# A change to a kernel

A Trainium2 kernel in raw Bass. Each change is traced through the code before it is run; then its result is given, and at the end why.

## The inputs

From the reference program:

~~~python
D_MODEL = 1024
BATCH = 1
SEQ = 128
DEPTH = 2
DEC_BATCH = 1
DEC_SEQ = 256
PAST_LEN = 128
GRID_W = 64
CHUNK = 128
Q_BLOCK = 128
EPS = 1e-6
H_SSD = 8
P_SSD = 64
D_SSD = H_SSD * P_SSD
G_SSD = 2
N_SSD = 64
CONV_W = 5
CONV_DIM = D_SSD + 2 * G_SSD * N_SSD
SSD_PROJ = D_SSD + CONV_DIM + 2 * H_SSD
H_RET = 4
DK_RET = 64
DV_RET = 64
D_RET = H_RET * DV_RET
RET_PROJ = 2 * H_RET * DK_RET + 2 * H_RET * DV_RET
H_MLA = 4
Q_RANK = 256
KV_RANK = 128
NOPE_DIM = 64
ROPE_DIM = 32
V_DIM = 64
D_MLA = H_MLA * V_DIM
MLA_PROJ = Q_RANK + KV_RANK + ROPE_DIM
ROPE_BASE = 10000.0
D_MIX = D_SSD + D_RET + D_MLA
D_IN = SSD_PROJ + RET_PROJ + MLA_PROJ
D_FF = -(-8 * D_MODEL // (3 * 256)) * 256
kernel_name = 'hybrid_ssd_retention_mla_diffusion_step'
~~~

The reference program's inputs, by name, type and shape:

~~~text
x_prompt: float32 [1, 128, 1024]
x_sample: float32 [1, 256, 1024]
c: float32 [1, 1024]
state_ssd: float32 [1, 2, 2, 8, 64, 64]
state_ret: float32 [1, 2, 2, 4, 64, 64]
cache_mla_ckv: float32 [1, 2, 128, 128]
cache_mla_krope: float32 [1, 2, 128, 32]
c_ctx: float32 [1024]
w_ada: float32 [2, 1024, 6144]
b_ada: float32 [2, 6144]
norm1_w: float32 [2, 1024]
w_in: float32 [2, 1024, 2736]
ssd_conv_w: float32 [2, 5, 768]
ssd_conv_b: float32 [2, 768]
ssd_dt_bias: float32 [2, 2, 8]
ssd_A_log: float32 [2, 2, 8]
ssd_D: float32 [2, 8]
ssd_norm_w: float32 [2, 512]
ret_decay_logit: float32 [2, 2, 4]
ret_gn_w: float32 [2, 256]
mla_q_norm_w: float32 [2, 256]
mla_w_uq: float32 [2, 256, 384]
mla_kv_norm_w: float32 [2, 128]
mla_w_ukv: float32 [2, 128, 512]
w_out: float32 [2, 1024, 1024]
norm2_w: float32 [2, 1024]
ffn_w1: float32 [2, 1024, 5632]
ffn_w2: float32 [2, 2816, 1024]
final_norm_w: float32 [1024]
~~~

## The kernel

This version passes the check below. Parts that the changes do not touch are left out, as marked.

~~~python
from contextlib import ExitStack
import numpy as np
import concourse.bass as bass
# ... lines 4 to 9 stand in the diff
P = 128
D = 1024
KD = D // P
DEPTH = 2
CTX, LAT = 128, 256
T = CTX + LAT
NCH = T // P
EPS = 1e-6
HS, HSG, NS = 8, 4, 64
HR, HM = 4, 4
RANKQ, RANKKV, ROPE, NOPE = 256, 128, 32, 64
# ... lines 21 to 27 left out
CS = (0, 132, 260)
# ... lines 29 to 38 left out
def ada_order():
    turns = [(0, 1)]
    for layer in range(DEPTH):
        first = 6 * layer
        turns += [(first + 2,), (first + 3, first + 4)] + [(p,) for p in range(first + 5, min(first + 8, 6 * DEPTH))]
    return [(p, k) for turn in turns for k in range(KD) for p in turn]
assert DEPTH == 2
def columns(*widths):
    return np.concatenate([[0], np.cumsum(widths)]).tolist()
# ... lines 48 to 57 stand in the diff
def program(nc, x_d, const_d, small_d, win_d, wdt_d, wout_d, wf1_d, wf2_d, wada_d, y_d, sssd_d, sret_d, ckv_d, kr_d):
    with ExitStack() as ctx:
        def sb(name, shape, dt=F32, stack=ctx):
            return stack.enter_context(nc.sbuf_tensor(name, shape, dt))
        def sem(name):
            return ctx.enter_context(nc.semaphore(name))
# ... lines 64 to 79 left out
        zeroed = sem("zeroed")
        cond_ready = sem("cond_ready")
        fact1 = sem("fact1")
# ... lines 83 to 88 stand in the diff
        gsq_ready = sem("gsq_ready")
        ms_ready = sem("ms_ready")
        ln_ready = sem("ln_ready")
# ... lines 92 to 99 left out
        v_ready = sem("v_ready")
# ... lines 101 to 106 left out
        cum_ready = sem("cum_ready")
# ... lines 108 to 111 left out
        st_ps = sem("st_ps")
        ssd_state = sem("ssd_state")
        score_ps = sem("score_ps")
        stm_ready = sem("stm_ready")
        row_ps = sem("row_ps")
        ec_ready = sem("ec_ready")
        qsc_ready = sem("qsc_ready")
# ... lines 119 to 125 stand in the diff
        ssd_gated = sem("ssd_gated")
        rexp_ready = sem("rexp_ready")
        rmat_ready = sem("rmat_ready")
        kv_ps = sem("kv_ps")
        kv_ready = sem("kv_ready")
        rvt_ready = sem("rvt_ready")
# ... lines 132 to 179 left out
        small = sb("small", [P, SMALLW])
        const = sb("const", [P, CONSTW])
        cond = sb("cond", [P, KD, CW])
# ... lines 183 to 188 stand in the diff
        with ExitStack() as region:
            hid_hi, hid_lo = (sb(n, [P, KF, T], F32R, region) for n in ("hid_hi", "hid_lo"))
        with ExitStack() as region:
            sq = sb("sq", [P, KD, T], F32, region)
            adaf = sb("adaf", [P, 3, 4, D], F32, region)
        with ExitStack() as region:
            u = sb("u", [P, 16, T], F32, region)
# ... lines 196 to 208 stand in the diff
            att = sb("att", [P, 4, NATT], F32, region)
            ter = sb("ter", [P, 2, HR], F32, region)
            cdr = sb("cdr", [P, 4], F32, region)
# ... lines 212 to 224 stand in the diff
            rq = [upad[:, 2 * d:2 * d + 2, 2:2 + CTX] for d in range(2)]
            kvt, qr = xt, ew[:, :, 0:2, :]
            rp = ew[:, :, 2:4, :]
            vtr = [stm[:, b].rearrange("p g i -> p (g i)") for b in range(2)]
            ry, ry2 = (xt[:].rearrange("p c n -> p (c n)")[:, b * 2 * T:(b + 1) * 2 * T]
                       .rearrange("p (m t) -> p m t", m=2) for b in range(2))
            with ExitStack() as part:
                kh = sb("kh", [P, HM, 512], F32, part)
                sb("attention_gap", [P, 6 * CONVT + NCH * 512 - HM * 512], F32, part)
                ck = sb("ck", [P, 512], F32, part)
                kr = sb("kr", [P, 512], F32, part)
                vm = sb("vm", [P, 4, 256], F32, part)
# ... lines 237 to 242 stand in the diff
            return small[:, k:k + n]
        def spread(ap, n, shape):
            return ap.unsqueeze(len(shape)).to_broadcast([P, *shape[1:], n])
        def over(ap, n):
            return ap.unsqueeze(1).to_broadcast([ap.shape[0], n, ap.shape[1]])
        ident, ones = cc(K_ID), cc(K_ONE)
        tri = (cc(K_U), cc(K_L))
        after = (cc(K_SL), cc(K_SU))
# ... lines 251 to 260 left out
        def _(sp):
            def load_ada(p, k, w=1):
                for half in range(w):
                    b = k * w + half
                    sp.wait_ge(ada_used, p * KD + b + 1)
                    sp.dma_start(adas[:, b % 4, :], wada_d[p * KD + b]).then_inc(ada_in[b % 4], 16)
            def load_w(L, n, j, dst, src):
                sp.wait_ge(w_split, L * NB + n + 1)
                sp.dma_start(dst, src).then_inc(stage_in[j], 16)
            sp.dma_start(const[:], const_d).then_inc(const_in, 16)
            sp.dma_start(x[:], x_d).then_inc(x_in, 16)
            with sp.Fori(0, DEPTH) as L:
                load_w(L, 0, 0, stage[:, 0, 0:P], wdt_d[L])
                load_w(L, 1, 1, stage[:, 1, :], win_d[L * (N_WIN - 1)])
                sp.wait_ge(rstd_ready, L * RSTD + 1)
                sp.dma_start(small[:], small_d[L]).then_inc(small_in, 16)
                for n in range(2, N_WIN):
                    load_w(L, n, n % 2, stage[:, n % 2, :], win_d[L * (N_WIN - 1) + (n - 1)])
# ... lines 279 to 285 stand in the diff
                for k in range(KD):
                    load_ada(L * 6 + 3, k, 2)
                sp.wait_ge(ret_state, L * 4 + 2)
                sp.dma_start(sret_d[L], rout[:].rearrange("p a b c -> p (a b c)")).then_inc(stored, 16)
                sp.wait_ge(ck_ready, L * 3 + 3)
                sp.dma_start(ckv_d[L], ck[:, 0:CTX]).then_inc(stored, 16)
                sp.dma_start(kr_d[L], u[KR0:KR0 + ROPE, U_KR, 0:CTX]).then_inc(stored, 16)
# ... lines 293 to 301 left out
                with sp.Fori(0, 3 - L * 2) as t:
                    i, p, turn = beside_ffn(L, t)
                    load_up(i)
                    sp.wait_ge(rstd_ready, L * RSTD + 7)
# ... lines 306 to 312 left out
            for k in range(0, KD, 2):
                sp.wait_ge(y_ready, k + 2)
                sp.dma_start(y_d[:, k:k + 2, :], sq[:, k:k + 2, :]).then_inc(stored, 16)
            sp.wait_ge(stored, 16 * (4 * DEPTH + KD // 2))
        @block.tensor
        def _(pe):
            mm, tp = nc.tensor.matmul, nc.tensor.transpose
# ... lines 320 to 365 left out
            with pe.Fori(0, DEPTH) as L:
# ... lines 367 to 388 left out
                for c in range(NCH):
                    last = tp(ps[:, 5, c * 16:c * 16 + 16], nt[0:16, 0, c * P:c * P + P], const[0:16, K_ID:K_ID + 16])
                last.then_inc(dt_tr, 1)
                win_block(3)
                pe.wait_ge(loga_ready, L * 2 + 2)
                for d in range(2):
# ... lines 395 to 407 stand in the diff
                    last.then_inc(tr_ps, 1)
                turn_values(0, 6)
                turn_values(1, 7)
                for c in range(NCH):
                    last = tp(ps[:, 5, P + c * P:P + c * P + P], v[:, 4, CS[c]:CS[c] + P], ident)
# ... lines 413 to 415 left out
                win_block(5)
                pe.wait_ge(tr_ready, L * 4 + 4)
# ... lines 418 to 427 stand in the diff
                        rows = slice(g * 64, g * 64 + 64)
                        if q:
                            pe.wait_ge(stm_ready, L * 12 + 2 * q)
                        mm(ps[:, 7, 0:P], v[rows, 4, CS[c]:CS[c] + P], v[rows, 5, CS[c]:CS[c] + P],
                           start=True, stop=True).then_inc(score_ps, 1)
# ... lines 433 to 451 stand in the diff
                                    last = tp(ps[:, 5 + cr, t * P:t * P + P], u[:, U_RK + t, cr * P:cr * P + P], ident)
                                last.then_inc(kv_ps, 1)
                        if q == 0:
# ... lines 455 to 486 stand in the diff
                    for r in range(HR):
                        o = (r % 2) * 64
                        last = mm(ps[o:o + 64, 5 + s % 2, (r // 2) * 64:(r // 2) * 64 + 64],
                                  kvt[:, c, r * 64:r * 64 + 64], vtr[s % 2][:, r * 64:r * 64 + 64], start=True, stop=True)
# ... lines 491 to 496 left out
                for c in range(NCH):
                    if c:
                        pe.wait_ge(rprob_ready, L * 3 + c)
                    for r in range(HR):
                        rows = slice((r % 2) * 64, (r % 2) * 64 + 64)
# ... lines 502 to 512 left out
                    for r in range(HR):
                        rows = slice((r % 2) * 64, (r % 2) * 64 + 64)
# ... lines 515 to 517 left out
                        if c:
                            for d in range(2):
                                if (c, d) in ((1, 0), (2, 1)):
                                    st = small[rows, C_H0R + d * 128 + m * 64:C_H0R + d * 128 + m * 64 + 64]
                                else:
                                    st = hr[rows, d, m, :]
# ... lines 524 to 527 left out
                mm(ps[hrow, 5, 0:LAT], perm, u[hrow, U_KR, CTX:T], start=True, stop=True).then_inc(krot_ps, 1)
# ... lines 529 to 685 left out
        def _(act):
            f = nc.scalar.activation
            def split_hi(L, n, j, width=BLK):
                act.wait_ge(w_used, L * NB + n + 1)
                act.wait_ge(stage_in[j], in_stage(L, n))
                f(whi[:, j, 0:width], stage[:, j, 0:width], ACT.Copy).then_inc(w_hi, 1)
# ... lines 692 to 696 left out
            def split_hi_at(L, i, k, j, width=BLK):
                act.wait_ge(w_used, L * NB + i * 2 + (k + 1))
                act.wait_ge(stage_in[j], in_stage(L, (i, k)))
                f(whi[:, j, 0:width], stage[:, j, 0:width], ACT.Copy).then_inc(w_hi, 1)
            def rstd(val, src, width, inv):
# ... lines 702 to 706 left out
                f(y, y, ACT.Exp, scale=-0.5).then_inc(y0_ready, 1)
            def square(k):
                f(sq[:, k, :], x[:, k, :], ACT.Square).then_inc(sq_ready, 1)
            def modulate(L, half):
                a, b = (8, 0) if half == 0 else (32, 24)
                act.wait_ge(fact1 if half == 0 else fact2, L * 2 + 2)
                for k in range(KD):
                    act.wait_ge(xn_ready, L * 16 + (half * KD + k + 1))
                    for st, t0, t1 in ((1, CTX, T), (0, 0, CTX))[:1 + k % 2]:
                        f(sq[:, k, t0:t1], sq[:, k, t0:t1], ACT.Identity, bias=modl[:, b + k, st:st + 1],
                          scale=modl[:, a + k, st:st + 1]).then_inc(h_whole, 1)
                    act.wait_ge(h_whole, L * 32 + half * 16 + 2 * k + 2)
                    f(h_hi[:, k, :], sq[:, k, :], ACT.Copy).then_inc(h_hi_ready, 1)
                    if half == 1 and k == 3:
                        split_hi(L, N_WIN + 5, 1)
                    if half == 0 and k == 3:
                        act.wait_ge(stage_in[0], in_stage(L, 2))
                        f(whi[:, 0, :], stage[:, 0, :], ACT.Copy).then_inc(w_hi, 1)
            def ffn_tile(L, i, j, width):
                act.wait_ge(w_used, L * NB + i * 2 + (j + N_WIN + N_WOUT + 3))
                act.wait_ge(hid_ready, L * N_F1 + i * 2 + (j + 1))
                f(ny[:, j, :], ps[:, 2 * j, 0:T], ACT.Silu).then_inc(silu_ready, 1)
                split_hi_at(L, i, N_WIN + N_WOUT + j + 2, j, width)
                act.wait_ge(hid_ready, L * N_F1 + i * 2 + (j + 3))
                f(hid_hi[:, bass.ds(i * 2 + j, 1), :], nt[:, j:j + 1, :], ACT.Copy).then_inc(hid_hi_ready, 1)
            def mix_high(L, k, src):
                if k < 6:
                    act.wait_ge(mix_src, L * 6 + k + 1)
                f(h_hi[:, k, :], src, ACT.Copy).then_inc(mix_hi, 1)
# ... lines 736 to 742 left out
            f(cond[:, :, 0:2], cc(K_COND, 2 * KD).rearrange("p (k s) -> p k s", s=2), ACT.Silu).then_inc(cond_ready, 1)
# ... lines 744 to 747 left out
            with act.Fori(0, DEPTH) as L:
                act.wait_ge(w_used, L * NB + 1)
                act.wait_ge(stage_in[0], in_stage(L, 0))
                f(dthi[:], stage[:, 0, 0:P], ACT.Copy).then_inc(w_hi, 1)
# ... lines 752 to 754 left out
                def silu_channels(t):
                    act.wait_ge(conv_ready, L * 6 + t + 1)
                    f(v[:, t, :], v[:, t, :], ACT.Silu, bias=sc(C_CB + t)).then_inc(v_ready, 1)
# ... lines 758 to 773 left out
                f(expa[:], sc(C_ALOG, 16), ACT.Exp).then_inc(exps_ready, 1)
# ... lines 775 to 777 left out
                f(sps[:], spp[:], ACT.Exp, scale=-1.0).then_inc(exps_ready, 1)
                win_out(3)
# ... lines 780 to 789 stand in the diff
                    f(xt[:, c, :], ps[:, 6 + c, :], ACT.Copy).then_inc(tr_ready, 1)
                act.wait_ge(tr_ps, L * 4 + 3)
                f(bt[:].rearrange("p c n -> p (c n)"), ps[:, 5, P:P + T], ACT.Copy).then_inc(tr_ready, 1)
                act.wait_ge(tr_ps, L * 4 + 4)
                f(xt[:, 2, :], ps[:, 0, :], ACT.Copy).then_inc(tr_ready, 1)
                win_out(5)
                for c in range(NCH):
# ... lines 797 to 815 stand in the diff
                                    f(rmt[d][:, r % 2, r // 2, :], cc((K_PF, K_PB)[d]), ACT.Exp,
                                      scale=lg[:, d * HR + r:d * HR + r + 1])
                                for m in range(2):
                                    f(rq[d][:, m, :], cc((K_IP, K_IB)[d]), ACT.Exp,
                                      scale=lg[:, 8 + 2 * m + d:9 + 2 * m + d])
                                f(ter[:, d, :], lg[:, d * HR:d * HR + HR], ACT.Exp, scale=cc(K_PC + d, 1))
                            f(cdr[:], lg[:, 8:12], ACT.Exp, scale=float(P)).then_inc(rexp_ready, 1)
# ... lines 823 to 828 left out
                f(ck[:, P:2 * P], sc(C_CKV, P), ACT.Copy).then_inc(ck_ready, 1)
                f(kr[rrow, 0:CTX], u[rrow, U_KR, 0:CTX], ACT.Copy).then_inc(kr_ready, 1)
                f(kr[rrow, CTX:2 * P], small[rrow, C_KR:C_KR + P], ACT.Copy).then_inc(kr_ready, 1)
# ... lines 832 to 840 left out
                for h in range(HM):
                    act.wait_ge(q_ps, L * HM + h + 1)
                    f(qh[0:96, h, :], ps[0:96, 2 + h % 2, 0:T], ACT.Copy).then_inc(q_taken, 1)
# ... lines 844 to 847 left out
                for h in range(HM):
                    act.wait_ge(k_ps, L * HM + h + 1)
                    f(kh[0:64, h, :], ps[0:64, 2 + h % 2, 0:512], ACT.Copy).then_inc(k_ready, 1)
                for kt in range(4):
                    act.wait_ge(vm_ps, L * 4 + kt + 1)
                    f(vm[:, kt, :], ps[:, 2 if kt % 2 else 7, 0:256], ACT.Copy).then_inc(vm_ready, 1)
                for i in range(NATT + 2):
# ... lines 855 to 861 left out
                    if i >= 2:
# ... lines 863 to 867 left out
                        f(pt[:, a % 2, 0:nk * P], ps[:, 2 + a % 2, 0:nk * P], ACT.Copy).then_inc(pt_ready, 1)
# ... lines 869 to 892 left out
                def down_split(i, m):
                    for j in range(2):
# ... lines 895 to 897 left out
                        f(whi[:, j, 0:F2BLK], stage[:, j, 0:F2BLK], ACT.Copy).then_inc(w_hi, 1)
# ... lines 899 to 917 left out
        def _(dve):
            steps = [0]
            tt, ts, stt = nc.vector.tensor_tensor, nc.vector.tensor_scalar, nc.vector.scalar_tensor_tensor
            def step(L, ins):
                steps[0] += 1
                ins.then_inc(dve_step, 1)
                dve.wait_ge(dve_step, (0 if L is None else L * DVE_STEPS) + steps[0])
# ... lines 925 to 944 left out
            def rstd(L, val, src, width, inv):
# ... lines 946 to 951 left out
                stt(n, t, 1.5, y, ALU.add, ALU.mult).then_inc(rstd_ready, 1)
                dve.wait_ge(rstd_ready, val + 1)
            def normed(L, half):
                def scaled(k):
                    tt(sq[:, k, :], x[:, k, :], nv[:, 0, :], ALU.mult).then_inc(xn_ready, 1)
# ... lines 957 to 959 left out
                for k in range(KD):
                    if k % 2 == 0:
                        dve.wait_ge(xn_ready, L * 16 + (half * KD + k + 1))
                        ts(sq[:, k, 0:CTX], sq[:, k, 0:CTX], modl[:, a + k, 0:1], modl[:, b + k, 0:1], ALU.mult,
                           ALU.add).then_inc(h_whole, 1)
                    if k + 2 < KD:
                        scaled(k + 2)
                    if k == KD - 1:
                        dve.wait_ge(w_split, L * NB + (2 if half == 0 else N_WIN + 5) + 3)
                    dve.wait_ge(h_hi_ready, L * 16 + (half * KD + k + 1))
                    tt(h_lo[:, k, :], sq[:, k, :], h_hi[:, k, :].bitcast(F32), ALU.subtract).then_inc(h_ready, 1)
            def mix_low(L, k, src):
                dve.wait_ge(mix_hi, L * KD + k + 1)
                tt(h_lo[:, k, :], src, h_hi[:, k, :].bitcast(F32), ALU.subtract).then_inc(mix_ready, 1)
# ... lines 974 to 979 left out
            def wout_residual(L, half, m, bank):
                if m % 4 == 3:
                    dve.wait_ge(w_used, L * NB + N_WIN + 2 * half + m // 4 + 3)
                else:
                    dve.wait_ge(wo_ps, L * 12 + half * 6 + m // 4 * 3 + m % 4 + 1)
# ... lines 985 to 995 left out
            dve.sem_inc(x_ready, 1)
            dve.sem_inc(mod_ready, 1)
# ... lines 998 to 1003 stand in the diff
                dve.wait_ge(w_hi, L * NB + 1)
                tt(dtlo[:], stage[:, 0, 0:P], dthi[:].bitcast(F32), ALU.subtract).then_inc(w_split, 1)
# ... lines 1006 to 1028 left out
                nc.vector.tensor_copy(nt[0:16, 0, :], ps[0:16, 0, 0:T]).then_inc(dt_taken, 1)
# ... lines 1030 to 1034 left out
                stt(spp[:], spx[:], -1.0, spx[:], ALU.mult, ALU.max).then_inc(abs_ready, 1)
                dve.wait_ge(exps_ready, L * 2 + 2)
                step(L, ts(spq[:], sps[:], 2.0, None, ALU.add))
                step(L, nc.vector.reciprocal(spq[:], spq[:]))
                step(L, tt(sps[:], sps[:], spq[:], ALU.mult))
                step(L, tt(spq[:], sps[:], sps[:], ALU.mult))
                step(L, ts(spp[:], spq[:], 1.0 / 15, None, ALU.mult))
                for odd in (13, 11, 9, 7, 5, 3):
                    step(L, stt(spp[:], spp[:], 1.0 / odd, spq[:], ALU.add, ALU.mult))
# ... lines 1044 to 1069 stand in the diff
                    dve.wait_ge(y_ps, L * 6 + 2 * c + 2)
                    for m in range(4):
                        vin = v[:, m, CS[c]:CS[c] + P]
                        last = stt(vin, vin, sc(C_DSK + m), ps[:, 4, m * P:m * P + P], ALU.mult, ALU.add)
                    last.then_inc(ssd_y, 1)
                for c in range(NCH):
# ... lines 1076 to 1106 stand in the diff
                            dve.wait_ge(rexp_ready, L + 1)
                            for d in range(2):
                                for o in range(2):
                                    last = stt(rmt[d][:, o], rmt[d][:, o], 0.125, over(tri[d], 2), ALU.mult, ALU.mult)
                            step(L, last)
                            tt(rm, rmt[0], rmt[1], ALU.add).then_inc(rmat_ready, 1)
                            ts(ter[:], ter[:], 0.125, None, ALU.mult).then_inc(rmat_ready, 1)
# ... lines 1114 to 1135 left out
                for c0, t0, t1 in ((0, 0, CTX), (LATC, CTX, T)):
                    z = u[:, U_Z:U_Z + 4, t0:t1]
                    tt(z, z, v[:, 0:4, c0:c0 + t1 - t0], ALU.mult).then_inc(ssd_gated, 1)
# ... lines 1139 to 1144 left out
                for m in range(4):
                    z = u[:, U_Z + m, :]
                    stt(z, z, sc(C_SN + m), nv[:, 0, :], ALU.mult, ALU.mult).then_inc(mix_src, 1)
# ... lines 1148 to 1150 left out
                for m in range(2):
                    q = u[:, U_MQ + m, :]
                    stt(q, q, sc(C_QN + m), nv[:, 0, :], ALU.mult, ALU.mult).then_inc(qn_ready, 1)
# ... lines 1154 to 1164 left out
                tt(ry[:], ry[:], ps[:, 0:2, 0:T], ALU.subtract).then_inc(centred, 1)
# ... lines 1166 to 1170 left out
                tt(kr[rrow, 256:512], kr[rrow, 256:512], rt[rrow, 0, :], ALU.add).then_inc(kr_ready, 1)
                dve.wait_ge(kr_ready, L * 3 + 3)
                nc.vector.tensor_copy(kh[rrow, :, :], over(kr[rrow, :], HM)).then_inc(kh_rope, 1)
                mixer_gates(L)
                for hp in range(2):
# ... lines 1176 to 1181 left out
                    tt(q, q, rt[rrow], ALU.add).then_inc(q_ready, 1)
# ... lines 1183 to 1185 left out
                for i in range(NATT + 1):
                    if i in (1, 2):
                        m = i - 1
                        step(L, stt(ry[:, m, :], ry[:, m, :], sc(C_GN + m), nv[:, m, :], ALU.mult, ALU.mult))
                        tt(ry[:, m, :], ry[:, m, :], u[:, U_G + m, :], ALU.mult).then_inc(mix_src, 1)
# ... lines 1191 to 1194 left out
                    if i < NATT:
# ... lines 1196 to 1198 left out
                        ts(att[:, 1, i:i + 1], att[:, 0, i:i + 1], -SCALE, None, ALU.mult).then_inc(max_ready, 1)
                    if i >= 1:
# ... lines 1201 to 1205 left out
                        ts(w, w, att[:, 3, a:a + 1], None, ALU.mult).then_inc(p_ready, 1)
# ... lines 1207 to 1223 left out
                def ffn_tile(i, j, width):
                    dve.wait_ge(silu_ready, L * N_F1 + i * 2 + (j + 1))
                    tt(nt[:, j, :], ny[:, j, :], ps[:, 2 * j + 1, 0:T], ALU.mult).then_inc(hid_ready, 1)
# ... lines 1227 to 1245 left out
                def ffn_out(i, m, more):
                    for j in range(2):
                        k = 2 * m + j + N_WIN + N_WOUT + N_F1
                        if m == 0 or more:
                            dve.wait_ge(w_hi, L * NB + i * 4 + (k + 3))
                            tt(wlo[:, j, 0:F2BLK], stage[:, j, 0:F2BLK], whi[:, j, 0:F2BLK].bitcast(F32),
                               ALU.subtract).then_inc(w_split, 1)
# ... lines 1253 to 1262 left out
            for k in range(KD):
                stt(sq[:, k, :], x[:, k, :], cc(K_FN + k, 1), nv[:, 0, :], ALU.mult, ALU.mult).then_inc(y_ready, 1)
        @block.gpsimd
        def _(pool):
            g = nc.gpsimd
            dtv = dts[:, 0:48].rearrange("p (c d h) -> p c d h", c=NCH, d=2)
            def split_lo(L, n, j):
                pool.wait_ge(w_split, L * NB + n + 2)
                pool.wait_ge(w_hi, L * NB + n + 1)
                g.tensor_tensor(wlo[:, j, :], stage[:, j, :], whi[:, j, :].bitcast(F32), ALU.subtract)\
                    .then_inc(w_split, 1)
# ... lines 1274 to 1297 stand in the diff
                                    spread(ter[:, d, :], 64, [P, HR]), ALU.mult).then_inc(rvt_ready, 1)
                pool.wait_ge(y_ps, L * 6 + 6)
                for c in range(1, NCH):
# ... lines 1301 to 1306 left out
def constants(b_ada, final_w, conds):
# ... lines 1308 to 1322 left out
    half = ROPE // 2
# ... lines 1324 to 1329 left out
    a[KR0:KR0 + ROPE, K_SIN:K_SIN + LAT] = np.sin(ang)
    for m in range(ROPE):
        if m % half < half // 2:
            a[KR0 + m + half // 2, K_PERM + KR0 + m] = -1.0
        else:
            a[KR0 + m - half // 2, K_PERM + KR0 + m] = 1.0
# ... lines 1336 to 1341 stand in the diff
           w_in, ssd_conv_w, ssd_conv_b, ssd_dt_bias, ssd_A_log, ssd_D, ssd_norm_w, ret_decay_logit, ret_gn_w,
           mla_q_norm_w, mla_w_uq, mla_kv_norm_w, mla_w_ukv, w_out, norm2_w, ffn_w1, ffn_w2, final_norm_w):
    import concourse.bacc as _bacc
    from concourse.bass_utils import run_bass_kernel_spmd as _run
    n = DEPTH
    cat = np.concatenate
    arr = np.asarray
# ... lines 1349 to 1361 left out
        return np.repeat(a, 64, axis=1)
    xt = cat([arr(x_prompt)[0], arr(x_sample)[0]]).T.reshape(KD, P, T).transpose(1, 0, 2)
# ... lines 1364 to 1369 left out
    wdt = blocks(w_in[:, :, 1280:1296], 16).reshape(n, P, P)
    wout = arr(w_out).reshape(n, 2, KW2, P, 2, 4, P).transpose(0, 1, 4, 3, 5, 2, 6).reshape(n * N_WOUT, P, BLK)
    f1 = arr(ffn_w1).reshape(n, D, 2, KF, P).transpose(0, 1, 3, 2, 4).reshape(n, D, 2 * DFF)
    wf1 = blocks(f1, 256).reshape(n * N_F1, P, BLK)
    wf2 = arr(ffn_w2).reshape(n, 2, KH2, P, KD, P).transpose(0, 4, 1, 3, 2, 5).reshape(n * N_F2, P, F2BLK)
    wada = arr(w_ada).reshape(n, KD, P, 6, D).transpose(0, 3, 1, 2, 4).reshape(n * 6 * KD, P, D)
# ... lines 1376 to 1382 stand in the diff
        tiles(ssd_conv_w).transpose(0, 2, 1, 3).reshape(n, P, -1), tiles(ssd_conv_b), tiles(ssd_norm_w),
        tiles(ret_gn_w), tiles(mla_q_norm_w), tiles(mla_kv_norm_w), by_rows(ssd_D),
        everywhere(ssd_dt_bias), everywhere(ssd_A_log), everywhere(ret_decay_logit), by_rows(ret_decay_logit),
        h0s, h0r, arr(cache_mla_ckv)[0].transpose(0, 2, 1), kr,
        arr(mla_w_uq).reshape(n, 2, P, 384).transpose(0, 2, 1, 3).reshape(n, P, 768), arr(mla_w_ukv)], axis=2)
# ... lines 1388 to 1397 left out
    for i, shape in enumerate(OUTS):
        args.append(nc.dram_tensor(f"out_{i}_dram", shape, F32, kind="ExternalOutput").ap())
    program(nc, *args)
# ... lines 1401 to 1407 stand in the diff
            np.ascontiguousarray(krope.transpose(0, 2, 1))[None])
~~~

## The check

Each version is built for the chip and then run in the instruction-level simulator with its race detector on. The run must end, and the outputs must be finite and agree with the reference within bounds. A version can fail by a data race, a semaphore race, a deadlock, NaN or inf, wrong values, a read of memory that it has not written, or a refusal by the build. The simulator fills memory that was never written with NaN and refuses most reads of bytes that still belong to an earlier tile.

## Change 1, to the kernel above

~~~diff
--- before.py
+++ after.py
@@ -4,6 +4,7 @@
 from concourse import mybir
 F32 = mybir.dt.float32
 F32R = mybir.dt.float32r
+BF16 = mybir.dt.bfloat16
 ALU = mybir.AluOpType
 ACT = mybir.ActivationFunctionType
 AX_X = mybir.AxisListType.X
@@ -48,10 +49,11 @@
 (C_N1, C_N2, C_CW, C_CB, C_SN, C_GN, C_QN, C_KN, C_DSK, C_DTB, C_ALOG, C_LGB, C_LGC, C_H0S, C_H0R, C_CKV, C_KR,
  C_UQ, C_UKV, SMALLW) = columns(KD, KD, CONVW * 6, 6, 4, 2, 2, 1, 4, 16, 16, 8, 4, 512, 256, P, P, 768, 512)
 (K_ID, K_U, K_L, K_SU, K_SL, K_BD, K_ONE, K_PF, K_PB, K_IP, K_IB, K_COS, K_SIN, K_PERM, K_PC, K_EPS, K_BADA, K_FN,
- K_COND, CONSTW) = columns(*[P] * 11, LAT, LAT, NOPE + ROPE, 2, 1, DEPTH * 48, KD, 2 * KD)
+ K_COND, K_SEL, CONSTW) = columns(*[P] * 11, LAT, LAT, NOPE + ROPE, 2, 1, DEPTH * 48, KD, 2 * KD, HS)
 U_RQ, U_RK, U_RV, U_MQ, U_CKV, U_KR, U_Z, U_G = 0, 2, 4, 6, 8, 9, 10, 14
 KR0 = NOPE
-DVE_STEPS = 68
+CUMR = (0, 64, 96)
+DVE_STEPS = 74
 RSTD = 6
 ATT = [(c, h) for c in range(NCH) for h in range(HM)]
 NATT = len(ATT)
@@ -83,6 +85,15 @@
         gate2_ready = sem("gate2_ready")
         gate1_ready = sem("gate1_ready")
         hs_decayed = sem("hs_decayed")
+        h0_copied = sem("h0_copied")
+        cumt_ps = sem("cumt_ps")
+        cumt_hi = sem("cumt_hi")
+        cumt_rest = sem("cumt_rest")
+        cumt_ready = sem("cumt_ready")
+        cc_ready = sem("cc_ready")
+        scaled = sem("scaled")
+        amat_ready = sem("amat_ready")
+        sel_ready = sem("sel_ready")
         fact2 = sem("fact2")
         sq_ready = sem("sq_ready")
         sq_used = sem("sq_used")
@@ -119,7 +130,6 @@
         seg_ready = sem("seg_ready")
         e_ready = sem("e_ready")
         prob_ready = sem("prob_ready")
-        vd_ready = sem("vd_ready")
         y_ps = sem("y_ps")
         ssd_y = sem("ssd_y")
         gates_ready = sem("gates_ready")
@@ -183,6 +193,7 @@
         adac = sb("adac", [P, 512])
         mod = sb("mod", [P, DEPTH * 48, 2])
         modl = sb("modl", [P, 48, 2])
+        sel = sb("sel", [P, HS], BF16)
         nv, ny, nt = (sb(n, [P, 2, T]) for n in ("nv", "ny", "nt"))
         upad = sb("upad", [P, 6, PADT])
         ps = ctx.enter_context(nc.psum_tensor("ps", [P, 8, 512], F32))
@@ -196,13 +207,14 @@
             bt = sb("bt", [P, NCH, P], F32, region)
             dts = sb("dts", [P, 60], F32, region)
             spx, spp, sps, spq = (sb(n, [P, 60], F32, region) for n in ("spx", "spp", "sps", "spq"))
-            loga = sb("loga", [P, NCH, 2, HS], F32, region)
+            loga_wide = sb("loga_wide", [P, 80], F32, region)
+            loga = loga_wide[:, 0:48].rearrange("p (c d h) -> p c d h", c=NCH, d=2)
             expa = sb("expa", [P, 16], F32, region)
             lg = sb("lg", [P, 12], F32, region)
             cum = sb("cum", [P, 2, NCH, HS], F32, region)
             tedt = sb("tedt", [P, 2, NCH, HS], F32, region)
-            cd = sb("cd", [P, 2, HSG], F32, region)
-            hs = sb("hs", [P, 2, 256], F32, region)
+            cd = sb("cd", [P, HS], F32, region)
+            late = sb("late", [P, 512], F32, region)[:]
             hr = sb("hr", [P, 2, 2, 64], F32, region)
             sout = sb("sout", [P, 2, 256], F32, region)
             rout = sb("rout", [P, 2, 2, 64], F32, region)
@@ -212,13 +224,15 @@
             with ExitStack() as part:
                 v = sb("v", [P, 6, CONVT], F32, part)
                 xt = sb("xt", [P, NCH, 512], F32, part)
-                vd = sb("vd", [P, 2, 512], F32, part)
+                amat = sb("amat", [P, 2, HSG, P], F32, part)
                 ew = sb("ew", [P, 2, HSG, P], F32, part)
                 stm = sb("stm", [P, 2, 2, P], F32, part)
                 with ExitStack() as edge:
                     ec = sb("ec", [P, 2, HSG, P], F32, edge)
+                    cstack = sb("cstack", [P, 2, LAT], F32, edge)
                 gsq = sb("gsq", [P, 4, T], F32, part)
-                vte = [a[:, d].rearrange("p h i -> p (h i)") for a in (ew,) for d in range(2)] + [vd[:, d] for d in range(2)]
+                cumt = sb("cumt", [P, 2 * T], BF16, part)
+                vte = [a[:, d].rearrange("p h i -> p (h i)") for a in (ew, amat) for d in range(2)]
             lat = slice(LATC + 2, LATC + 2 + LAT)
             rmt = [upad[:, 2 * d:2 * d + 2, lat].rearrange("p o (m i) -> p o m i", m=2) for d in range(2)]
             rm = upad[:, 4:6, lat].rearrange("p o (m i) -> p o m i", m=2)
@@ -237,6 +251,9 @@
                 rt = sb("rt", [P, 2, LAT], F32, part)
                 qh = sb("qh", [P, HM, T], F32, part)
             pr, pt = (adas[:, b, 0:2 * T].rearrange("p (b t) -> p b t", b=2) for b in range(2))
+        enter = (small[:, C_H0S:C_H0S + 512], late)
+        halves = (slice(0, 64), slice(64, P))
+        cum_rows = ps[:, 6:8, :].rearrange("p b t -> p (b t)")[:, 0:2 * T]
         def cc(k, n=P):
             return const[:, k:k + n]
         def sc(k, n=1):
@@ -279,7 +296,7 @@
                     for k in ADA_BESIDE.get(n - 1, ()):
                         load_ada(L * 6 + 2, k)
                     if n == 8:
-                        sp.wait_ge(ssd_state, L * 2 + 1)
+                        sp.wait_ge(ssd_state, L * 3 + 1)
                         sp.dma_start(sssd_d[L], sout[:].rearrange("p a b -> p (a b)")).then_inc(stored, 16)
                 for i in range(2):
                     load_w(L, N_WIN + i, i, stage[:, i, :], wout_d[L * N_WOUT + i])
@@ -395,13 +412,20 @@
                     mm(ps[:, 5, d * 24:d * 24 + 24], tri[d], loga[:, :, d, :], start=True, stop=True)
                     mm(ps[:, 5, 48 + d * 24:72 + d * 24], after[d], loga[:, :, d, :], start=True, stop=True)
                 for c, d in STATE_JOBS[2:]:
-                    for g in range(2):
-                        last = mm(ps[g * 64:g * 64 + 64, 5, 96 + d * 4:100 + d * 4], ones[:, 0:64],
-                                  loga[:, c, d, g * 4:g * 4 + 4], start=True, stop=True)
+                    last = mm(ps[d * 64:d * 64 + 64, 5, 96:96 + HS], ones[:, 0:64], loga[:, c, d, :],
+                              start=True, stop=True)
                 last.then_inc(cum_ps, 1)
+                for c in range(NCH):
+                    for d in range(2):
+                        b, i0 = 6 + c // 2, (c % 2) * 256 + d * P
+                        rows = loga_wide[:, (2 * c + d) * HS:(2 * c + d) * HS + 32]
+                        for r in range(0, P, 32):
+                            last = mm(ps[r:r + 32, b, i0:i0 + P], rows, tri[d], start=True, stop=True)
+                last.then_inc(cumt_ps, 1)
                 win_block(4)
                 pe.wait_ge(v_ready, L * 6 + 6)
                 pe.wait_ge(cum_ready, L * 3 + 3)
+                pe.wait_ge(cumt_rest, L + 1)
                 def turn_values(c, bank):
                     for t in range(4):
                         last = tp(ps[:, bank, t * P:t * P + P], v[:, t, CS[c]:CS[c] + P], ident)
@@ -418,10 +442,12 @@
                 for s, (c, d) in enumerate(STATE_JOBS):
                     pe.wait_ge(vte_ready, L * 4 + s + 1)
                     for g in range(2):
-                        last = mm(ps[g * 64:g * 64 + 64, 6 + s // 2, d * 256:d * 256 + 256],
+                        last = mm(ps[d * 64:d * 64 + 64, 6 + s // 2, g * 256:g * 256 + 256],
                                   bt[:, c, g * 64:g * 64 + 64], vte[s][:, g * 256:g * 256 + 256], start=True, stop=True)
                     last.then_inc(st_ps, 1)
-                pe.wait_ge(ssd_state, L * 2 + 2)
+                pe.wait_ge(ssd_state, L * 3 + 3)
+                pe.wait_ge(cumt_ready, L * 2 + 2)
+                pe.wait_ge(sel_ready, 1)
                 for c in range(NCH):
                     for g in range(2):
                         q = 2 * c + g
@@ -433,19 +459,20 @@
                         if q:
                             pe.wait_ge(seg_ready, L * 6 + q)
                         if q >= 3:
-                            pe.wait_ge(ec_ready, L * 4 + q - 2)
-                        for d in range(2):
-                            for hh in range(HSG):
-                                h = g * HSG + hh
-                                last = mm(ps[:, 5 + d, hh * P:hh * P + P],
-                                          loga[:, c, d, h:h + 1].to_broadcast([P, P]), tri[d], start=True, stop=True)
+                            pe.wait_ge(ec_ready, L * 8 + 2 * (q - 2))
+                        for hh in range(HSG):
+                            h = g * HSG + hh
+                            for d in range(2):
+                                i0 = (2 * c + d) * P
+                                last = mm(ps[:, 5 + d, hh * P:hh * P + P], sel[:, h:h + 1].to_broadcast([P, P]),
+                                          cumt[:, i0:i0 + P], start=True, stop=True)
                         last.then_inc(row_ps, 1)
                         if q == 0:
                             ada_turn(L * TURNS + 1)
                         win_block(6 + q)
                         if q == 5:
                             pe.wait_ge(seg_ready, L * 6 + 6)
-                            pe.wait_ge(ec_ready, L * 4 + 4)
+                            pe.wait_ge(ec_ready, L * 8 + 8)
                             pe.wait_ge(stm_ready, L * 12 + 12)
                             for cr in range(NCH):
                                 for t in range(4):
@@ -455,32 +482,27 @@
                             pe.wait_ge(mod_ready, L * TURNS + 3)
                         if g == 0 and c:
                             pe.wait_ge(ssd_y, L * 3 + c)
-                        pe.wait_ge(vd_ready, L * 6 + 2 * c + 2)
                         if c:
                             pe.wait_ge(qsc_ready, L * 4 + q - 1)
-                        pe.wait_ge(prob_ready, L * 12 + 2 * q + 2)
-                        for hh in range(HSG):
-                            h = g * HSG + hh
-                            o = (h % 2) * 64
-                            out = ps[o:o + 64, 4, (h // 2) * P:(h // 2) * P + P]
-                            for d in range(2):
-                                last = mm(out, vd[:, d, h * 64:h * 64 + 64], ew[:, d, hh, :], start=(d == 0),
-                                          stop=(d == 1 and c == 0))
+                        pe.wait_ge(prob_ready, L * 6 + q + 1)
+                        for pair in range(2):
+                            heads = (2 * pair, 2 * pair + 1)
+                            outs = [ps[o:o + 64, 4, (2 * g + pair) * P:(2 * g + pair) * P + P] for o in (0, 64)]
+                            for hh, out in zip(heads, outs):
+                                h = g * HSG + hh
+                                last = mm(out, xt[:, c, h * 64:h * 64 + 64], ew[:, q % 2, hh, :], start=True, stop=(c == 0))
                             if c:
-                                for d in range(2):
-                                    if (c, d) in ((1, 0), (2, 1)):
-                                        st = small[rows, C_H0S + d * 256 + hh * 64:C_H0S + d * 256 + hh * 64 + 64]
-                                    else:
-                                        st = hs[rows, d, hh * 64:hh * 64 + 64]
-                                    last = mm(out, st, ec[rows, d, hh, :], start=False, stop=(d == 1))
+                                for hh, out in zip(heads, outs):
+                                    s0 = (g * HSG + hh) * 64
+                                    last = mm(out, enter[c - 1][:, s0:s0 + 64], ec[:, g, hh, :], start=False, stop=True)
                         last.then_inc(y_ps, 1)
                 def mean_square(n, tiles):
                     pe.wait_ge(gsq_ready, L * 4 + n)
                     for m, src in enumerate(tiles):
                         last = mm(ps[:, 7, 0:T], ones, src, start=(m == 0), stop=(m == len(tiles) - 1))
                     last.then_inc(ms_ready, 1)
-                pe.wait_ge(kv_ready, L * 3 + 3)
                 for s, (c, d) in enumerate(STATE_JOBS):
+                    pe.wait_ge(kv_ready, L * 3 + max(c + 1, min(s + 1, 2)))
                     pe.wait_ge(rvt_ready, L * 4 + s + 1)
                     if s >= 2:
                         pe.wait_ge(ret_state, L * 4 + s - 1)
@@ -780,10 +802,17 @@
                 act.wait_ge(cum_ps, L + 1)
                 f(cum[:].rearrange("p d c h -> p (d c h)"), ps[:, 5, 0:48], ACT.Copy).then_inc(cum_ready, 1)
                 f(tedt[:].rearrange("p d c h -> p (d c h)"), ps[:, 5, 48:96], ACT.Exp).then_inc(cum_ready, 1)
-                f(cd[:].rearrange("p d h -> p (d h)"), ps[:, 5, 96:104], ACT.Exp).then_inc(cum_ready, 1)
+                f(cd[:], ps[:, 5, 96:96 + HS], ACT.Exp).then_inc(cum_ready, 1)
+                act.wait_ge(cumt_ps, L + 1)
+                f(cumt[:], cum_rows, ACT.Copy).then_inc(cumt_hi, 1)
                 for t in range(6):
                     silu_channels(t)
                 use_exp_and_ln()
+                act.wait_ge(v_ready, L * 6 + 6)
+                for g in range(2):
+                    rows = slice(g * 64, g * 64 + 64)
+                    for half in range(2):
+                        f(cstack[half * 64:half * 64 + 64, g, :], v[rows, 5, CS[1]:CS[1] + LAT], ACT.Copy).then_inc(cc_ready, 1)
                 win_out(4)
                 for c in range(2):
                     act.wait_ge(tr_ps, L * 4 + c + 1)
@@ -797,19 +826,23 @@
                     for g in range(2):
                         q = 2 * c + g
                         if c:
-                            rows = slice(g * 64, g * 64 + 64)
                             act.wait_ge(row_ps, L * 6 + q + 1)
                             act.wait_ge(y_ps, L * 6 + q)
-                            f(ec[rows].rearrange("p d h i -> p d (h i)"), ps[rows, 5:7, :], ACT.Exp)\
-                                .then_inc(ec_ready, 1)
+                            for d in range(2):
+                                half = slice(d * 64, d * 64 + 64)
+                                f(ec[half, g].rearrange("p h i -> p (h i)"), ps[half, 5 + d, :], ACT.Exp).then_inc(ec_ready, 1)
                         act.wait_ge(seg_ready, L * 6 + q + 1)
-                        w = ew[:].rearrange("p d h i -> p (d h i)")
+                        w = ew[:, q % 2].rearrange("p h i -> p (h i)")
                         f(w, w, ACT.Exp).then_inc(e_ready, 1)
                         if q == 5:
-                            for cr in range(NCH):
+                            for cr in range(NCH - 1):
                                 act.wait_ge(kv_ps, L * 3 + cr + 1)
                                 f(kvt[:, cr, :], ps[:, 5 + cr, :], ACT.Copy).then_inc(kv_ready, 1)
                         win_out(6 + q)
+                        if q == 5:
+                            act.wait_ge(y_ps, L * 6 + 6)
+                            act.wait_ge(kv_ps, L * 3 + NCH)
+                            f(kvt[:, NCH - 1, :], ps[:, 5 + NCH - 1, :], ACT.Copy).then_inc(kv_ready, 1)
                         if q == 0:
                             for d in range(2):
                                 for r in range(HR):
@@ -998,6 +1031,7 @@
             dve.sem_inc(rstd_ready, 1)
             dve.sem_inc(w_split, 2)
             dve.sem_inc(hid_ready, 2)
+            nc.vector.tensor_copy(sel[:], cc(K_SEL, HS)).then_inc(sel_ready, 1)
             ada_rows(0, 2)
             ada_mod(0, 0, 2)
             with dve.Fori(0, DEPTH) as L:
@@ -1044,26 +1078,38 @@
                 ts(spx[:], spx[:], 0.0, None, ALU.max)
                 step(L, stt(spp[:], spp[:], 1.0, sps[:], ALU.add, ALU.mult))
                 step(L, stt(dts[:], spp[:], 2.0, spx[:], ALU.mult, ALU.add))
-                stt(loga[:].rearrange("p c d h -> p c (d h)"), dts[:, 0:48].rearrange("p (c n) -> p c n", c=NCH), -1.0,
+                nc.vector.memset(loga_wide[:, 48:80], 0.0)
+                stt(loga.rearrange("p c d h -> p c (d h)"), dts[:, 0:48].rearrange("p (c n) -> p c n", c=NCH), -1.0,
                     over(expa[:], NCH), ALU.mult, ALU.mult).then_inc(loga_ready, 1)
                 ts(lg[:], dts[:, 48:60], -1.0, None, ALU.mult).then_inc(loga_ready, 1)
                 conv_pair(2)
                 conv_pair(4)
+                dve.wait_ge(cumt_hi, L + 1)
+                rest = ny[:].rearrange("p a t -> p (a t)")
+                tt(rest, cum_rows, cumt[:], ALU.subtract).then_inc(cumt_rest, 1)
+                dve.wait_ge(cumt_rest, L + 1)
+                low = slice(CUMR[1], P)
+                nc.vector.tensor_copy(cumt[low, :], rest[low]).then_inc(cumt_ready, 1)
+                dve.wait_ge(cumt_ready, L * 2 + 1)
+                low = slice(CUMR[2], P)
+                tt(cumt[low, :], rest[low], cumt[low, :], ALU.subtract).then_inc(cumt_ready, 1)
                 dve.wait_ge(cum_ready, L * 3 + 3)
                 for d in range(2):
                     tt(tedt[:, d], tedt[:, d], dts[:, 0:48].rearrange("p (c d h) -> p d c h", c=NCH, d=2)[:, d],
                        ALU.mult).then_inc(tedt_ready, 1)
                 dve.wait_ge(w_split, L * NB + 5 + 3)
                 split_lo(L, 6, 0)
-                h4 = "p (d h n) -> p (d h) n"
-                tt(hs[:].rearrange("p d (h n) -> p (d h) n", h=HSG), sc(C_H0S, 512).rearrange(h4, d=2, h=HSG),
-                   spread(cd[:].rearrange("p d h -> p (d h)"), 64, [P, 2 * HSG]), ALU.mult).then_inc(hs_decayed, 1)
+                h8 = "p (h n) -> p h n"
+                dve.wait_ge(h0_copied, L + 1)
+                for d, half in enumerate(halves):
+                    tt(enter[1 - d][half].rearrange(h8, h=HS), small[half, C_H0S:C_H0S + 512].rearrange(h8, h=HS),
+                       cd[half].unsqueeze(2).to_broadcast([64, HS, 64]), ALU.mult).then_inc(hs_decayed, 1)
                 dve.wait_ge(st_ps, L * 4 + 2)
                 nc.vector.tensor_copy(sout[:].rearrange("p d n -> p (d n)"), ps[:, 6, :]).then_inc(ssd_state, 1)
                 dve.wait_ge(st_ps, L * 4 + 4)
-                dve.wait_ge(hs_decayed, L + 1)
-                hf = hs[:].rearrange("p d n -> p (d n)")
-                tt(hf, hf, ps[:, 7, :], ALU.add).then_inc(ssd_state, 1)
+                dve.wait_ge(hs_decayed, L * 2 + 2)
+                for d, half in enumerate(halves):
+                    tt(enter[1 - d][half], enter[1 - d][half], ps[half, 7, :], ALU.add).then_inc(ssd_state, 1)
                 split_lo(L, 7, 1)
                 ada_rows(L * 6 + 2)
                 def skip(c):
@@ -1076,31 +1122,34 @@
                     for g in range(2):
                         q = 2 * c + g
                         dve.wait_ge(score_ps, L * 6 + q + 1)
+                        if q >= 2:
+                            dve.wait_ge(amat_ready, L * 6 + q - 1)
                         for d in range(2):
                             tt(stm[:, d, g, :], ps[:, 7, 0:P], tri[d], ALU.mult).then_inc(stm_ready, 1)
                         dve.wait_ge(row_ps, L * 6 + q + 1)
-                        if q:
-                            dve.wait_ge(y_ps, L * 6 + q)
+                        if q >= 2:
+                            dve.wait_ge(y_ps, L * 6 + q - 1)
                         if c:
-                            dve.wait_ge(ec_ready, L * 4 + q - 1)
-                        for d in range(2):
-                            for hh in range(HSG):
-                                h = g * HSG + hh
-                                last = ts(ew[:, d, hh, :], ps[:, 5 + d, hh * P:hh * P + P], cum[:, d, c, h:h + 1], 0.0,
-                                          ALU.subtract, ALU.min)
+                            dve.wait_ge(ec_ready, L * 8 + 2 * (q - 1))
+                        for hh in range(HSG):
+                            h = g * HSG + hh
+                            last = ts(ew[:, q % 2, hh, :], ps[:, 5, hh * P:hh * P + P], cum[:, 0, c, h:h + 1], None, ALU.subtract)
+                        step(L, last)
+                        for hh in range(HSG):
+                            h = g * HSG + hh
+                            last = stt(ew[:, q % 2, hh, :], ps[:, 6, hh * P:hh * P + P], cum[:, 1, c, h:h + 1],
+                                       ew[:, q % 2, hh, :], ALU.subtract, ALU.min)
                         last.then_inc(seg_ready, 1)
                         if q == 0:
                             ada_mod(L * TURNS + 1, L * 6 + 2)
                         if c and g == 0:
                             skip(c - 1)
                         if c:
-                            rows = slice(g * 64, g * 64 + 64)
-                            w = ec[rows].rearrange("p d h i -> p (d h) i")
-                            tt(w, w, over(v[rows, 5, CS[c]:CS[c] + P], 2 * HSG), ALU.mult).then_inc(qsc_ready, 1)
+                            dve.wait_ge(cc_ready, L * 4 + 4)
+                            tt(ec[:, g], ec[:, g], over(cstack[:, g, (c - 1) * P:c * P], HSG), ALU.mult).then_inc(qsc_ready, 1)
                         dve.wait_ge(e_ready, L * 6 + q + 1)
-                        dve.wait_ge(stm_ready, L * 12 + 2 * q + 2)
-                        for d in range(2):
-                            tt(ew[:, d], ew[:, d], over(stm[:, d, g, :], HSG), ALU.mult).then_inc(prob_ready, 1)
+                        dve.wait_ge(amat_ready, L * 6 + q + 1)
+                        tt(ew[:, q % 2], ew[:, q % 2], amat[:, q % 2], ALU.mult).then_inc(prob_ready, 1)
                         if q < 5:
                             split_lo(L, 8 + q, q % 2)
                         if q == 4:
@@ -1274,24 +1323,33 @@
             with pool.Fori(0, DEPTH) as L:
                 for n in (1, 2, 4, 5):
                     split_lo(L, n, n % 2)
+                g.tensor_copy(late, small[:, C_H0S:C_H0S + 512]).then_inc(h0_copied, 1)
                 pool.wait_ge(tedt_ready, L * 2 + 2)
                 pool.wait_ge(tr_ready, L * 4 + 4)
                 h8 = "p (h n) -> p h n"
                 for s, (c, d) in enumerate(STATE_JOBS):
                     g.tensor_tensor(vte[s].rearrange(h8, h=HS), xt[:, c, :].rearrange(h8, h=HS),
                                     spread(tedt[:, d, c, :], 64, [P, HS]), ALU.mult).then_inc(vte_ready, 1)
+                pool.wait_ge(st_ps, L * 4 + 4)
+                back = nt[:].rearrange("p a t -> p (a t)")[:, 0:HSG * P].rearrange("p (h i) -> p h i", h=HSG)
                 for c in range(NCH):
-                    if c == 0:
-                        pool.wait_ge(st_ps, L * 4 + 4)
-                    else:
-                        pool.wait_ge(y_ps, L * 6 + 2 * c)
-                    for d in range(2):
-                        g.tensor_tensor(vd[:, d].rearrange(h8, h=HS), xt[:, c, :].rearrange(h8, h=HS),
-                                        spread(dtv[:, c, d, :], 64, [P, HS]), ALU.mult).then_inc(vd_ready, 1)
+                    for gr in range(2):
+                        q = 2 * c + gr
+                        pool.wait_ge(stm_ready, L * 12 + 2 * q + 2)
+                        if q >= 2:
+                            pool.wait_ge(prob_ready, L * 6 + q - 1)
+                        if q:
+                            pool.wait_ge(amat_ready, L * 6 + q)
+                        for d, out in enumerate((amat[:, q % 2], back)):
+                            g.tensor_tensor(out, over(stm[:, d, gr, :], HSG),
+                                            spread(dtv[:, c, d, gr * HSG:gr * HSG + HSG], P, [P, HSG]), ALU.mult)\
+                                .then_inc(scaled, 1)
+                        pool.wait_ge(scaled, L * 12 + 2 * q + 2)
+                        g.tensor_tensor(amat[:, q % 2], amat[:, q % 2], back, ALU.add).then_inc(amat_ready, 1)
                 pool.wait_ge(rmat_ready, L * 2 + 2)
-                pool.wait_ge(kv_ready, L * 3 + 3)
-                pool.wait_ge(prob_ready, L * 12 + 12)
+                pool.wait_ge(amat_ready, L * 6 + 6)
                 for s, (c, d) in enumerate(STATE_JOBS):
+                    pool.wait_ge(kv_ready, L * 3 + c + 1)
                     if s >= 2:
                         pool.wait_ge(rst_ps, L * 4 + s - 1)
                     g.tensor_tensor(vtr[s % 2].rearrange(h8, h=HR), kvt[:, c, 256:512].rearrange(h8, h=HR),
@@ -1336,6 +1394,8 @@
     a[:, K_BADA:K_BADA + DEPTH * 48] = b_ada
     a[:, K_FN:K_FN + KD] = final_w
     a[:, K_COND:K_COND + 2 * KD] = conds
+    for r in CUMR:
+        a[r:r + HS, K_SEL:K_SEL + HS] = np.eye(HS)
     return a
 OUTS = [(P, KD, T), (DEPTH, P, 512), (DEPTH, P, 256), (DEPTH, P, CTX), (DEPTH, ROPE, CTX)]
 def kernel(x_prompt, x_sample, c, state_ssd, state_ret, cache_mla_ckv, cache_mla_krope, c_ctx, w_ada, b_ada, norm1_w,
@@ -1376,7 +1436,7 @@
     wada = wada[[p * KD + k for p, k in ada_order()]]
     kr = np.zeros((n, P, P), np.float32)
     kr[:, KR0:KR0 + ROPE] = arr(cache_mla_krope)[0].transpose(0, 2, 1)
-    h0s = arr(state_ssd)[0].reshape(n, 2, 2, HSG, 64, 64).transpose(0, 2, 4, 1, 3, 5).reshape(n, P, 512)
+    h0s = arr(state_ssd)[0].transpose(0, 1, 3, 2, 4).reshape(n, P, 512)
     h0r = arr(state_ret)[0].reshape(n, 2, 2, 2, 64, 64).transpose(0, 3, 4, 1, 2, 5).reshape(n, P, 256)
     small = cat([
         tiles(norm1_w), tiles(norm2_w),
@@ -1401,7 +1461,7 @@
     r = _run(nc, [arrays], core_ids=[0]).results[0]
     y, ss, sr, ckv, krope = (r[f"out_{i}_dram"] for i in range(len(OUTS)))
     y = y.transpose(2, 1, 0).reshape(T, D)
-    ss = ss.reshape(n, 2, 64, 2, HSG, 64).transpose(0, 3, 1, 4, 2, 5).reshape(1, n, 2, HS, 64, 64)
+    ss = ss.reshape(n, 2, 64, HS, 64).transpose(0, 1, 3, 2, 4).reshape(1, n, 2, HS, 64, 64)
     sr = sr.reshape(n, 2, 64, 2, 2, 64).transpose(0, 3, 4, 1, 2, 5).reshape(1, n, 2, HR, 64, 64)
     return (np.ascontiguousarray(y[:CTX])[None], np.ascontiguousarray(y[CTX:])[None], np.ascontiguousarray(ss),
             np.ascontiguousarray(sr), np.ascontiguousarray(ckv.transpose(0, 2, 1))[None],
~~~

### Trace

1. The diff in order.
 - Header: adds `BF16`, the `K_SEL` columns and `CUMR`; `DVE_STEPS` goes from 68 to 74.
 - Semaphores: nine added, `vd_ready` removed.
 - Buffers: `sel`, `loga_wide` (80 columns), `cd` [P,8], `late` for `hs`, `amat` for `vd`, `cstack` beside `ec`, and `cumt` (bf16) after `gsq`.
 - SP: waits `ssd_state` at `L*3+1`.
 - PE: `cd` by direction halves, cumulative rows in banks 6 and 7, states by direction, row broadcast from `sel`/`cumt`, one masked matmul per head, and staged `kv_ready` waits.
 - ACT: `cumt`, `cstack`, `ec` by halves, `kvt` 2 delayed.
 - DVE: the bf16 split, `enter`, one `ew` slot per q.
 - Pool: `late` copy, `amat` build.
 - Host: `K_SEL`, new layout of `h0s` and `ss`.

2. Cumulative rows. `loga_wide[:, (2*c+d)*HS : +32]` runs from 0:32 at (0,0) to 40:72 at (2,1), inside 80. Columns 48:80 get `memset` on DVE ahead of the `stt` that signals `loga_ready`, and PE waits `L*2+2`. The output at (c,d) is bank `6+c//2`, column `(c%2)*256+d*128`, which flattens to `(2c+d)*128`, the same `i0` used later. Each 32-row group repeats the window, so partitions r..r+7 hold heads 0..7 for r = 0, 32, 64, 96.

3. The split. ACT writes bf16 hi into all rows. DVE, after `cumt_hi`, writes `rest = cum - hi` into `ny`, then mid into rows 64.., then `rest - mid` into rows 96... Each step waits on the former (`cumt_rest`, `cumt_ready` at `L*2+1`). `sel` has an identity at 0, 64 and 96 only, so rows 32..63 contribute zero times a finite number. The fp32 sum of three bf16 parts keeps about 24 bits. Is each operand legal? One PSUM input per DVE operation, both SBUF inputs starting in the same quadrant (64 or 96), and bf16 is written to SBUF only.

4. Bank 6/7 reuse. `turn_values(0, 6)` follows `pe.wait_ge(cumt_rest, L + 1)`, which comes after both the ACT and the DVE read. Does `win_block(4)` touch banks 6 or 7? Its body is left out, so nothing rests on it.

5. Could this cycle? ACT reaches `cumt_ps` after `cum_ps`, before `silu_channels`. DVE finishes `conv_pair(4)` before waiting `cumt_hi`; the convolutions fed an ACT loop that comes ahead of `win_out(4)`, so they need nothing later. No cycle appears.

6. States. Rows are direction d, columns g*256, i.e. h*64. Bank 7 holds jobs 2 and 3; from the old `(c, d) in ((1, 0), (2, 1))` test these are (1,0) and (2,1). `enter[0]` = small: rows 0:64 are the untouched forward h0; rows 64: become `h0*cd + S(2,1)`. `enter[1]` = late: rows 0:64 are `h0*cd + S(1,0)`; rows 64: stay h0 from the copy. That is what chunks 1 and 2 enter with. DVE waits `h0_copied`, then `hs_decayed` at `L*2+2`; `ssd_state` is 1+2 per layer, matching 3L+1 and 3L+3.

7. Does Pool read `small` before its load? Its preceding `split_lo` of block 5 waits `w_hi`, which ACT raises after `modulate` waited `fact1`. That factor should derive from the norm weights in `small`; the DVE line computing it is left out. The next layer's load waits `rstd_ready`, behind all `y_ps`.

8. `min` in place of two exponentials. loga is negative. For j<i the forward difference is negative and the backward positive; for j>i the reverse; on the diagonal both are near 0. The minimum picks the direction whose triangle is non-zero, and `amat` sums `score*tri[d]*dt[d]`. So one exponential serves both, and none overflows.

9. The q loop, q=0: DVE writes `stm` (count 2). Pool waits 2, scales into `amat[:,0]` and `back`, waits `scaled` 2, adds: `amat_ready` 1. DVE writes `ew[:,0]` from bank 5, steps, then `stt` from bank 6: `seg_ready` 1. ACT exponentiates, DVE multiplies: `prob_ready` 1, PE proceeds.
 q=2: stm slot 0 was read by Pool at q=0, closed by `amat_ready` 1. `ew` slot 0 waits `y_ps` 1; `amat` slot 0 waits `prob_ready` 1; `back` waits `amat_ready` 2. ACT raises `ec_ready` to 2, DVE waits `2*(2-1)`=2.
 q=5: `ec_ready` 8, `prob_ready` 6, `scaled` 12, `qsc_ready` 4. Six new `step` calls agree with 74-68.

10. `ec[half, g]` takes direction d from partitions d*64 of bank 5+d. `cstack` has C of group g in both halves, over columns 132..387, which are chunks 1 and 2 contiguous. PE then contracts 128 rows (d,n) of `enter` with it. `cc_ready` is 4 per layer. ACT shifts partitions 0:64 to 64:128; each operand still steps one row at dim 0.

11. Bank 4 accumulation. In each pair, even heads write partitions 0:64 and odd 64:128, both with start, then both accumulate. The Trainium skill, on PSUM, says a first matmul clears bits over the bank for the quadrants written only; the halves are separate quadrants, so neither clears the other. The next pair starts after the former pair is closed.

12. `xt` is now read by PE in y, and `kvt` aliases it. PE waited `tr_ready` `L*4+4`. ACT overwrites slots 0 and 1 after `kv_ps` 1 and 2. Those transposes sit behind y for q=0..4 on PE, and the TensorE page of the Trainium skill says matmuls finish in program order. Slot 2 waits `act.wait_ge(y_ps, L * 6 + 6)`. The state loop waits kv counts 1, 2, 2, 3, releasing bank 5, then 6, before each write. Pool's `vtr` (alias of `stm`) waits `amat_ready` 6.

13. Overlays. `ec`+`cstack` = 4096+2048 = 6144, the size of `gsq`; `gsq` belongs to work behind the last `qsc`. ck+kr+vm+rt+qh = 4096 words ends exactly at the end of `gsq`, leaving `cumt` alone. `ck` covers `amat`, last read before `prob_ready` 6, hence before `y_ps` 6 on ACT. `back` in `nt` starts after `st_ps` 4, past the dt transposes.

14. Space. The u region: u 24576, small tiles about 9968 (including `late` and the two state outputs), then 9312+6144+4096+4096+2048+6144+1536 = 33376, about 67920. The hidden pair is 2*22*384*4 = 67584. So the peak rises by roughly 336 bytes plus 48 for `sel` and const. The rest, from partly unseen declarations, sums near 144 KB, total about 212500 against about 212,800; it appears to fit, though not provable.

15. `sel` copy reads `const` on DVE. Its `const_in` wait would stand in the left-out lines before `sem_inc`; unprinted. `scaled` as a function is local to `normed`, so the semaphore name survives in Pool. Host transposes (n,d,a,h,b) match partition (d,a) and column (h,b) both ways.

16. No fault follows from the printed lines. The riskiest new access is ACT's write over `xt` slot 2 while PE reads it, closed by the `y_ps` wait. Residual risk lies in space and the unseen `const_in` wait. The forecast is a pass.

Verdict before the run: it passes the check (chance of passing: 80 in 100).

### Result

The version passed the check. It also gave the right result on a Trainium2 chip.

## Why change 1 passed

A near version failed with a data race:

~~~text
PsumBankConflict: PSUM bank conflict (core 0): PE WRITE(ps) and the earlier Activation READ(ps) both use PSUM bank 6, partitions 0-31, and nothing orders them: the earlier instruction is Activation instruction #113 and engine PE is only synchronized with Activation instructions through #112.
Prior Instruction I-3629 : ACT Activation wait:S[kv_ps]>=R[Activation_tmp_3626] out=[dt.float32@xt_set+512:[[1536, 128], [1, 512]]] in=[dt.float32@ps_set+3072:[[4096, 128], [1, 512]], 0, 1, 0] func=ActivationFunctionType.Copy  update:S[kv_ready]++1
[cut]
~~~

From that version to this one:

~~~diff
--- before.py
+++ after.py
@@ -503,5 +503,5 @@
                     last.then_inc(ms_ready, 1)
                 for s, (c, d) in enumerate(STATE_JOBS):
-                    pe.wait_ge(kv_ready, L * 3 + c + 1)
+                    pe.wait_ge(kv_ready, L * 3 + max(c + 1, min(s + 1, 2)))
                     pe.wait_ge(rvt_ready, L * 4 + s + 1)
                     if s >= 2:
~~~

PSUM bank 6 at the start of the state loop is the place the near run shows breaking. State job `s` writes bank `5 + s % 2`, while Activation still copies the transposed chunks out of banks 5, 6 and 7, one `kv_ready` each. The job's chunk decides which `kvt` it reads; its position decides which bank it overwrites.

With `c + 1`, job 1, likely chunk 0, waits only for count 1. That covers its operand `kvt` 0, but bank 6 is released by count 2. The message names that copy: it reads `ps_set+3072` (6 × 512, bank 6), writes `xt_set+512` (`kvt` slot 1) and raises `kv_ready`. The part of the message shown does not name the PE write; likely it is job 1's matmul.

`max(c + 1, min(s + 1, 2))` gives 1, 2, 2, 3 for the four jobs, taking jobs 0 and 1 as chunk 0 and jobs 2 and 3 as (1, 0) and (2, 1). The first write to bank 5 thus follows count 1 and the first to bank 6 follows count 2. Before the change `pe.wait_ge(kv_ready, L * 3 + 3)` covered all of it.

The rule is the checker's, in the message: two engines must not use one PSUM bank and quadrant when nothing orders them; the Trainium skill's PSUM page says that they must not touch one bank and quadrant at once. The near version on a chip: not run.

The trace in hindsight. The forecast was right. Step 12 decided it: "The state loop waits kv counts 1, 2, 2, 3, releasing bank 5, then 6, before each write". The near run shows this order matters; step 16 instead ranked the `xt` slot 2 write as riskiest, which no shown run tests without its wait.

Step 3, "(64 or 96)", is false: only the subtraction at partition 96 has two SBUF inputs; the copy at 64 has one. Step 13, "`ck` covers `amat`", is false: `ck` holds 512 words and `amat` 1024; `kr` covers the other half.

Steps 4, 7 and 15 left unseen lines open, steps 6 and 12 infer `STATE_JOBS`, and step 14's total is an estimate. The pass settles, for the simulator, the space, the `sel` load and the `small` read.

To carry over. When one wait for all PSUM evacuations is split into per-job waits, check for each job both the chunk it reads and the bank it overwrites, and wait for the larger count.
